# A change to a kernel

A Trainium2 kernel in Tile for eight cores. Each change is traced through the code before it is run; then its result is given, and at the end why.

## The inputs

From the reference program:

~~~python
D_MODEL = 1024
BATCH = 1
SEQ = 256
DEPTH = 1
DEC_BATCH = 1
DEC_SEQ = 512
PAST_LEN = 128
D_MIX = D_MODEL
MLA_HEADS = 8
MLA_NOPE = 64
MLA_ROPE = 32
MLA_V = 64
Q_RANK = 256
KV_RANK = 128
DIFF_HEADS = 4
DIFF_HEAD_DIM = 64
DIFF_ROT = DIFF_HEAD_DIM // 4
ROPE_THETA = 500000.0
Q_BLOCK = 128
N_GROUPS = 4
EXPERTS_PER_GROUP = 8
N_EXPERTS = N_GROUPS * EXPERTS_PER_GROUP
TOP_K_IN_GROUP = 2
EXPERT_FF = 256
EPS = 1e-6
D_DIFF_QK = DIFF_HEADS * 2 * DIFF_HEAD_DIM
D_DIFF_V = DIFF_HEADS * 2 * DIFF_HEAD_DIM
SPLIT_POINTS = (Q_RANK, Q_RANK + KV_RANK, Q_RANK + KV_RANK + MLA_ROPE,
                Q_RANK + KV_RANK + MLA_ROPE + D_DIFF_QK,
                Q_RANK + KV_RANK + MLA_ROPE + 2 * D_DIFF_QK)
D_IN = Q_RANK + KV_RANK + MLA_ROPE + 2 * D_DIFF_QK + D_DIFF_V
kernel_name = "hybrid_mla_diffattn_hmoe_encoder"
~~~

The reference program's inputs, by name, type and shape, before any split over the cores:

~~~text
x_prompt: bfloat16 [1, 256, 1024]
x_sample: bfloat16 [1, 512, 1024]
attn_norm: bfloat16 [1, 1024]
w_in: bfloat16 [1, 1024, 1952]
q_norm: bfloat16 [1, 256]
w_uq: bfloat16 [1, 256, 768]
kv_norm: bfloat16 [1, 128]
w_ukv: bfloat16 [1, 128, 1024]
diff_lq1: bfloat16 [1, 64]
diff_lk1: bfloat16 [1, 64]
diff_lq2: bfloat16 [1, 64]
diff_lk2: bfloat16 [1, 64]
diff_subln: bfloat16 [1, 128]
w_out: bfloat16 [1, 1024, 1024]
ffn_norm: bfloat16 [1, 1024]
router_group: bfloat16 [1, 1024, 4]
router_group_bias: bfloat16 [1, 4]
router_expert: bfloat16 [1, 1024, 32]
router_expert_bias: bfloat16 [1, 32]
w_gate: bfloat16 [1, 32, 1024, 256]
w_up: bfloat16 [1, 32, 1024, 256]
w_down: bfloat16 [1, 32, 256, 1024]
final_norm: bfloat16 [1024]
~~~

## The kernel

This version passes the check below. Parts that the changes do not touch are left out, as marked.

~~~python
import numpy as np
import concourse.tile as tile
import concourse.bass as bass
from concourse import mybir
C8 = ("core_a", "core_b", "hbm")
BF = mybir.dt.bfloat16
F16 = mybir.dt.float16
F32 = mybir.dt.float32
F32R = mybir.dt.float32r
ACT = mybir.ActivationFunctionType
OP = mybir.AluOpType
AX = mybir.AxisListType
GROUPS = [list(range(8))]
EPS = 1e-6
SLOTS = 388
CAP = 386
I32 = mybir.dt.int32
U16 = mybir.dt.uint16
LAMBDA_INIT = 0.8 - 0.6 * float(np.exp(-0.0))
# ... lines 20 to 24 left out
def _rope_tab(n, rot):
    half = rot // 2
    inv = 500000.0 ** (-np.arange(half, dtype=np.float32) / np.float32(half))
    ang = np.arange(n, dtype=np.float32)[:, None] * inv[None, :].astype(np.float32)
    c, s = np.cos(ang).astype(np.float32), np.sin(ang).astype(np.float32)
    return np.concatenate([c, c], 1), np.concatenate([-s, s], 1)
def kernel(tc, ins, outs):
    nc = tc.nc
    PE, DVE, ACTE, POOL, SP = nc.tensor, nc.vector, nc.scalar, nc.gpsimd, nc.sync
    cd, sd = _rope_tab(512, 16)
    pos_tiles = [np.arange(128), 128 + np.arange(128)] + [128 * j + np.arange(128) for j in range(4)]
    dcs = np.stack([np.concatenate([cd[p], sd[p]], 1) for p in pos_tiles], 1)
    cm, sm_ = _rope_tab(512, 32)
    pos_nat = np.concatenate([np.arange(256), np.arange(512)])
    mcs = np.zeros((128, 2, 768), np.float32)
    mcs[64:96, 0] = cm[pos_nat].T
    mcs[64:96, 1] = np.concatenate([-sm_[pos_nat][:, :16], sm_[pos_nat][:, 16:]], 1).T
    own = np.stack([np.concatenate([32 * r + np.arange(32), 64 * r + np.arange(64)]) for r in range(8)])
    ocs = np.concatenate([cm[own], sm_[own]], -1)
    t_dcs = nc.inline_tensor(np.ascontiguousarray(dcs.reshape(128, 192)), name="t_dcs")
    t_mcs = nc.inline_tensor(np.ascontiguousarray(mcs[64:96].reshape(32, 1536)), name="t_mcs")
    t_ocs = nc.inline_tensor(np.ascontiguousarray(ocs.reshape(768, 64)), name="t_ocs")
    t_id = nc.inline_tensor(np.eye(128, dtype=np.float32), name="t_id")
    rt = np.zeros((128, 640), np.float32)
# ... lines 49 to 55 stand in the diff
    t_rt = nc.inline_tensor(rt.astype(np.float16), name="t_rt")
    pid = nc.sync.partition_id()
    from contextlib import ExitStack
    with ExitStack() as es:
        cp = es.enter_context(tc.sbuf_pool(name="const", bufs=1))
        wp = es.enter_context(tc.sbuf_pool(name="wts", bufs=1))
        pp = es.enter_context(tc.psum_pool(name="ps", bufs=2))
        es1 = ExitStack()
        xp = es1.enter_context(tc.sbuf_pool(name="xs", bufs=2))
        ap = es1.enter_context(tc.sbuf_pool(name="act", bufs=1))
        def psum(tag, shape, dt=F32):
            return pp.tile(shape, dt, name=tag, tag=tag, bufs=1 if tag == "acc" else 2)
        dmy = pp.tile([128, 512], F32, name="dmy", tag="dmy", bufs=1)
        def warm(n, rhs):
            with tc.high_priority(-4000):
                for _ in range(n):
# ... lines 72 to 84 stand in the diff
        wd = wp.tile([128, 8, 256], BF, name="wdiff")
        xts = [ap.tile([128, 1024], BF, name=f"xt{i}") for i in range(6)]
        def xload(i):
            src = ins["x_prompt"][0, i * 128:(i + 1) * 128, :] if i < 2 else ins["x_sample"][0, (i - 2) * 128:(i - 1) * 128, :]
            SP.dma_start(out=xts[i][:], in_=src)
        SP.dma_start(out=wd[:, :, 0:64], in_=w_in_v[:, :, bass.ds(416 + pid * 64, 64)])
        SP.dma_start(out=wd[:, :, 64:128], in_=w_in_v[:, :, bass.ds(928 + pid * 64, 64)])
        SP.dma_start(out=idf[:], in_=t_id[:, :])
        xload(2)
        SP.dma_start(out=wd[:, :, 128:256], in_=w_in_v[:, :, bass.ds(1440 + (pid // 2) * 128, 128)])
# ... lines 95 to 97 left out
        SP.dma_start(out=xo[0:32, :], in_=ins["x_prompt"][0, bass.ds(pid * 32, 32), :])
        SP.dma_start(out=xo[32:96, :], in_=ins["x_sample"][0, bass.ds(pid * 64, 64), :])
        xload(5)
        SP.dma_start(out=wlat[:], in_=w_in_v[:, :, 0:416])
        xload(0)
        xload(1)
        ocst = cp.tile([96, 64], F32, name="ocst")
        SP.dma_start(out=ocst[:], in_=t_ocs[bass.ds(pid * 96, 96), :])
        dcst = cp.tile([128, 6, 32], F32, name="dcst")
        SP.dma_start(out=dcst[:], in_=t_dcs[:, :].rearrange("p (i c) -> p i c", i=6))
        mcst = cp.tile([128, 2, 768], F32, name="mcst")
        SP.dma_start(out=mcst[64:96], in_=t_mcs[:, :].rearrange("p (i c) -> p i c", i=2))
        wuq = wp.tile([128, 2, 96], BF, name="wuq")
        SP.dma_start(out=wuq[:], in_=ins["w_uq"][0].rearrange("(p k) n -> p k n", k=2))
        wukv = wp.tile([128, 128], BF, name="wukv")
        SP.dma_start(out=wukv[:], in_=ins["w_ukv"][0])
        lamv = cp.tile([128, 4, 64], BF, name="lamv")
        for j, n in enumerate(["diff_lq1", "diff_lk1", "diff_lq2", "diff_lk2"]):
            SP.dma_start(out=lamv[:, j, :], in_=ins[n][0:1, :].to_broadcast([128, 64]))
        rw = wp.tile([128, 8, 36], BF, name="rw")
        SP.dma_start(out=rw[:, :, 0:4], in_=ins["router_group"][0].rearrange("(p k) n -> p k n", k=8))
        SP.dma_start(out=rw[:, :, 4:36], in_=ins["router_expert"][0].rearrange("(p k) n -> p k n", k=8))
# ... lines 120 to 125 stand in the diff
        wg = wp.tile([128, 4, 8, 256], BF, name="wg")
        wu = wp.tile([128, 4, 8, 256], BF, name="wu")
        wdn = wp.tile([128, 4, 2, 1024], BF, name="wdn")
        rth = cp.tile([128, 640], F16, name="rth")
        SP.dma_start(out=rth[:], in_=t_rt[:, :])
        idb = cp.tile([128, 128], BF, name="idb")
        DVE.tensor_copy(idb[:], idf[:])
        idh = cp.tile([128, 128], F16, name="idh")
        DVE.tensor_copy(idh[:], idf[:])
        ones_b = cp.tile([128, 128], BF, name="ones_b")
# ... lines 136 to 141 stand in the diff
        POOL.memset(ones_f[:], 1.0)
        ones_r = cp.tile([128, 128], F32R, name="ones_r")
        DVE.tensor_copy(ones_r[:], ones_f[:])
        g = cp.tile([128, 28], F32, name="g")
        DVE.tensor_copy(g[:, 0:8], gv[:, 0:8])
        DVE.tensor_copy(g[:, 8:28], gv[:, 8:28])
        epst = cp.tile([128, 1], F32, name="epst")
        POOL.memset(epst[:], EPS)
        up1 = rth[:, 0:96]
        lp = cp.tile([128, 2, 64], F32, name="lp")
        DVE.tensor_tensor(lp[:], in0=lamv[:, 0::2, :], in1=lamv[:, 1::2, :], op=OP.mult)
        ls = cp.tile([128, 2], F32, name="ls")
        DVE.reduce_sum(ls[:], lp[:], axis=AX.X)
        le = cp.tile([128, 2], F32, name="le")
        ACTE.activation(le[:], ls[:], ACT.Exp)
        nlam = cp.tile([128, 1], F32, name="nlam")
        DVE.scalar_tensor_tensor(nlam[:], in0=le[:, 1:2], scalar=-LAMBDA_INIT, in1=le[:, 0:1], op0=OP.add, op1=OP.subtract)
        warm(30, wones[:])
        def rstd_of(out, ssq, n):
            np_ = out.shape[0]
            ACTE.activation(out, ssq, ACT.Ln, bias=epst[:np_, 0:1], scale=1.0 / n)
            ACTE.activation(out, out, ACT.Exp, scale=-0.5)
# ... lines 164 to 167 left out
        xoT = cp.tile([128, 8, 96], BF, name="xoT")
        def gained(xt, n, keep):
            tp = psum("st", [128, 8, n], BF)
            for k in range(8):
                PE.transpose(tp[:, k, :], xt[:n, k::8], idb[:n, :n])
            f = xp.tile([128, 8, n], F32, name="xf", tag="xf", bufs=1)
            DVE.tensor_tensor(f[:], in0=tp[:], in1=g[:, 0:8].unsqueeze(2).to_broadcast([128, 8, n]), op=OP.mult)
            ACTE.copy(keep[:], tp[:])
            hi = xp.tile([128, 8, n], BF, name="xh", tag="xh", bufs=1)
            ACTE.copy(hi[:], f[:])
            lo = xp.tile([128, 8, n], BF, name="xl", tag="xl", bufs=1)
            DVE.tensor_tensor(lo[:], in0=f[:], in1=hi[:], op=OP.subtract)
# ... lines 180 to 182 left out
        for k in range(8):
            ACTE.activation(wdh[:, k, :], wd[:, k, :], ACT.Copy, scale=g[:, k:k + 1])
            if k < 6:
                DVE.scalar_tensor_tensor(wdl[:, k, :], in0=wd[:, k, :], scalar=g[:, k:k + 1], in1=wdh[:, k, :], op0=OP.mult, op1=OP.subtract)
        wdf = xp.tile([128, 2, 256], F32, name="wdf", tag="xf", bufs=1)
        POOL.tensor_tensor(wdf[:], in0=wd[:, 6:8, :], in1=g[:, 6:8].unsqueeze(2).to_broadcast([128, 2, 256]), op=OP.mult)
        POOL.tensor_tensor(wdl[:, 6:8, :], in0=wdf[:], in1=wdh[:, 6:8, :], op=OP.subtract)
        qk = ap.tile([128, 6, 128], F32, name="qk")
        vdh = ap.tile([128, 6, 128], F16, name="vdh")
        vdl = ap.tile([128, 6, 128], F16, name="vdl")
# ... lines 193 to 195 left out
        qhl = ap.tile([128, 6, 128], F16, name="qhl")
        khh = ap.tile([128, 6, 128], F16, name="khh")
        kll = ap.tile([128, 6, 128], F16, name="kll")
        qT = ap.tile([128, 768], F16, name="qT")
        kTh = ap.tile([128, 768], F16, name="kTh")
        kTl = ap.tile([128, 768], F16, name="kTl")
        def xproj(i):
            tp = psum("tp", [128, 8, 128], BF)
            for k in range(8):
                PE.transpose(tp[:, k, :], xts[i][:, k::8], idb[:])
            xT = xp.tile([128, 8, 128], BF, name="xT", tag="xT", bufs=3)
            DVE.tensor_copy(xT[:], tp[:])
# ... lines 208 to 220 left out
        def qkfinish(i0, i1):
# ... lines 222 to 233 left out
            for m_, (s0, d) in enumerate([(qhl, qT), (khh, kTh), (kll, kTl)]):
                tp = psum("st", [128, n, 128], F16)
# ... lines 236 to 278 left out
        with tc.collective(replica_groups=GROUPS, shared_outs=[call[:]], sems=1) as cc:
            (recv,) = cc.sems
            inc = cc.remote_dma_broadcast_einops(call[:].rearrange("p r a b c -> p r (a b c)"), cth[:].rearrange("p a b c -> p (a b c)"), remote_sem=recv, repeat="R p f -> S p R f")
            cc.wait_inc(recv, inc, acquire=[call[:]])
# ... lines 283 to 288 left out
        def attention(nm, s_pairs, v_parts, scale, dst):
            for (c0, n) in ((256, 512), (0, 256)):
                i0, nt = c0 // 128, n // 128
                ops = psum("acc", [128, n])
                for q in range(nt):
                    i = i0 + q
                    sp = psum("mm", [128, n])
                    for j, (qo, ko, pr_) in enumerate(s_pairs):
                        PE.matmul(sp[:], lhsT=qo[pr_, i * 128:(i + 1) * 128], rhs=ko[pr_, c0:c0 + n], start=(j == 0), stop=(j == len(s_pairs) - 1))
                    mx = xp.tile([128, 4], F32, name="mx" + nm, tag="mx", bufs=3)
                    DVE.tensor_reduce(mx[:, 0:1], sp[:], axis=AX.X, op=OP.max, negate=True)
                    DVE.tensor_scalar(mx[:, 1:2], in0=mx[:, 0:1], scalar1=scale, scalar2=None, op0=OP.mult)
                    P = xp.tile([128, 512], F16, name="P" + nm, tag="P", bufs=3)
                    ACTE.activation(P[:, 0:n], sp[:], ACT.Exp, bias=mx[:, 1:2], scale=scale, accum_out=mx[:, 2:3])
                    DVE.reciprocal(mx[:, 3:4], mx[:, 2:3])
                    DVE.tensor_scalar(P[:, 0:n], in0=P[:, 0:n], scalar1=mx[:, 3:4], scalar2=None, op0=OP.mult)
                    warm(4, P[:, 0:256])
                    tp = psum("st", [128, nt, 128], F16)
                    for kt in range(nt):
                        PE.transpose(tp[:, kt, :], P[:, kt * 128:kt * 128 + 128], idh[:])
                    PT = xp.tile([128, 4, 128], F16, name="PT" + nm, tag="PT", bufs=3)
                    (ACTE.copy if q % 2 == 0 else DVE.tensor_copy)(PT[:, 0:nt, :], tp[:])
                    for kt in range(nt):
                        for j, v in enumerate(v_parts):
                            PE.matmul(ops[:, q * 128:(q + 1) * 128], lhsT=v[:, i0 + kt, :], rhs=PT[:, kt, :], start=(kt == 0 and j == 0), stop=(kt == nt - 1 and j == len(v_parts) - 1))
                f0, f1 = (0, 32) if c0 == 0 else (32, 96)
                ACTE.copy(dst[:, :, f0:f1], ops[:].rearrange("p (s f) -> p s f", s=8))
        def gated(dma, after):
            tc.add_manual_dep(dma.ins, after.ins.name, mybir.DependencyInfo(mybir.DependencyClass.Sync, mybir.DependencyReason.DATA), reason="load after exchange")
        def alltoall(dst, src):
            with tc.collective(replica_groups=GROUPS, shared_outs=[dst[:]], sems=1) as cc:
                (recv,) = cc.sems
                inc = cc.remote_dma_broadcast_einops(dst[:], src[:], remote_sem=recv, rearrange="R p S f -> S p R f")
                cc.wait_inc(recv, inc, acquire=[dst[:]])
        ALL = slice(0, 128)
        od = ap.tile([128, 8, 96], F32, name="od")
        attention("d", [(qT, kTh, ALL), (qT, kTl, ALL)], [vdh, vdl], 0.125, od)
        ed = cp.tile([128, 8, 96], F32, name="ed")
# ... lines 327 to 330 left out
        wv2 = wp.tile([128, 128], BF, name="wv2")
        DVE.tensor_copy(wv2[:, 0:64], wukv[:, 64:128])
        DVE.tensor_copy(wv2[:, 64:128], wukv[:, 64:128])
        qmh = ap.tile([96, 768], F16, name="qmh")
        qml = ap.tile([96, 768], F16, name="qml")
        kmh = ap.tile([96, 768], F16, name="kmh")
        kml = ap.tile([96, 768], F16, name="kml")
        qmf = ap.tile([96, 768], F32, name="qmf")
        qt1 = ap.tile([96, 512], F32, name="qt1")
        vmh = ap.tile([128, 6, 128], F16, name="vmh")
        vml = ap.tile([128, 6, 128], F16, name="vml")
        def cat(c0):
            return (0, 32) if c0 == 0 else (32, 96)
# ... lines 344 to 352 stand in the diff
            for j in range(2):
                for hl in range(2):
                    PE.matmul(qr[64:96, :], lhsT=wrot[:, j, :], rhs=call[:, :, hl, j, f0:f1], start=(j == 0 and hl == 0), stop=(j == 1 and hl == 1))
            for hl in range(2):
                PE.matmul(kp[:], lhsT=wukv[:, 0:64], rhs=call[:, :, hl, 2, f0:f1], start=(hl == 0), stop=(hl == 1))
            cs = slice(c0, c0 + n)
            DVE.tensor_tensor(qmf[64:96, cs], in0=qp[64:96, :], in1=mcst[64:96, 0, cs], op=OP.mult)
            DVE.tensor_tensor(qt1[64:96, 0:n], in0=qr[64:96, :], in1=mcst[64:96, 1, cs], op=OP.mult)
            ACTE.copy(qmf[0:64, cs], qp[0:64, :])
            DVE.tensor_tensor(qmf[64:96, cs], in0=qmf[64:96, cs], in1=qt1[64:96, 0:n], op=OP.add)
            DVE.tensor_copy(qmh[:, cs], qmf[:, cs])
            POOL.tensor_tensor(qml[:, cs], in0=qmf[:, cs], in1=qmh[:, cs], op=OP.subtract)
            ACTE.copy(kmh[0:64, cs], kp[:])
            DVE.tensor_tensor(kml[0:64, cs], in0=kp[:], in1=kmh[0:64, cs], op=OP.subtract)
            for hl, dstk in enumerate((kmh, kml)):
                krope = POOL.tensor_copy(dstk[64:96, cs].rearrange("p (s f) -> p s f", s=8), call[64:96, :, hl, 3, f0:f1])
                if call_seen is None:
                    call_seen = krope
                    for e in (1, 0, 2, 3):
                        gated(SP.dma_start(out=wg[:, e], in_=ins["w_gate"][0, bass.ds(pid + 8 * e, 1)].rearrange("o (p k) n -> p (o k) n", k=8)), krope)
                        gated(SP.dma_start(out=wu[:, e], in_=ins["w_up"][0, bass.ds(pid + 8 * e, 1)].rearrange("o (p k) n -> p (o k) n", k=8)), krope)
        ckn = ap.tile([128, 2, 768], F16, name="ckn")
        for hl in range(2):
# ... lines 376 to 387 stand in the diff
        dseen = DVE.scalar_tensor_tensor(of[:], in0=ed[:, 1::2, :], scalar=nlam[:, 0:1], in1=ed[:, 0::2, :], op0=OP.mult, op1=OP.add)
        for e in (1, 0, 2, 3):
            gated(SP.dma_start(out=wdn[:, e], in_=ins["w_down"][0, bass.ds(pid + 8 * e, 1)].rearrange("o (p k) n -> p (o k) n", k=2)), dseen)
        osq = cp.tile([128, 4, 96], F32R, name="osq")
        DVE.tensor_tensor(osq[:], in0=of[:], in1=of[:], op=OP.mult)
        oms = psum("mm", [128, 4 * 96])
        PE.matmul(oms[:], lhsT=ones_r[:], rhs=osq[:].rearrange("p h f -> p (h f)"), start=True, stop=True)
        ors = cp.tile([128, 4, 96], F32, name="ors")
        rstd_of(ors[:].rearrange("p h f -> p (h f)"), oms[:], 128)
        DVE.tensor_tensor(of[:], in0=of[:], in1=ors[:], op=OP.mult)
        sgl = cp.tile([128, 1], F32, name="sgl")
        DVE.tensor_scalar(sgl[:], in0=g[:, 27:28], scalar1=1.0 - LAMBDA_INIT, scalar2=None, op0=OP.mult)
# ... lines 400 to 457 stand in the diff
        DVE.tensor_reduce(gmx[:], lgs[:, 0:4], axis=AX.X, op=OP.max)
        ngm = ap.tile([96, 1], F32, name="ngm")
        DVE.tensor_scalar(ngm[:], in0=gmx[:], scalar1=-1.0, scalar2=None, op0=OP.mult)
        ge = ap.tile([96, 4], F32, name="ge")
        gs = ap.tile([96, 1], F32, name="gs")
        ACTE.activation(ge[:], lgs[:, 0:4], ACT.Exp, bias=ngm[:, 0:1], accum_out=gs[:])
        goh = ap.tile([96, 4], F32, name="goh")
        DVE.tensor_scalar(goh[:], in0=lgs[:, 0:4], scalar1=gmx[:, 0:1], scalar2=None, op0=OP.is_ge)
        wsel = ap.tile([96, 8, 4], F32, name="wsel")
        el_v = lgs[:, 4:36].rearrange("p (g e) -> p e g", g=4)
        DVE.tensor_tensor(wsel[:], in0=el_v, in1=goh[:].unsqueeze(1).to_broadcast([96, 8, 4]), op=OP.mult)
# ... lines 469 to 475 left out
        ACTE.activation(we[:], wl[:], ACT.Exp, bias=nw[:, 0:1])
        wm = ap.tile([96, 8], F32, name="wm")
        ws = ap.tile([96, 1], F32, name="ws")
        DVE.scalar_tensor_tensor(wm[:], in0=wl[:], scalar=w8[:, 1:2], in1=we[:], op0=OP.is_ge, op1=OP.mult, accum_out=ws[:])
# ... lines 480 to 485 left out
        DVE.tensor_tensor(gates[:], in0=wm[:].unsqueeze(2).to_broadcast([96, 8, 4]), in1=goh[:].unsqueeze(1).to_broadcast([96, 8, 4]), op=OP.mult)
        gl = ap.tile([96, 8, 4], F32, name="gl")
        with tc.collective(replica_groups=GROUPS, shared_outs=[gl[:]], sems=1) as cc:
            (recv,) = cc.sems
            inc = cc.remote_dma_broadcast_einops(gl[:], gates[:], remote_sem=recv, rearrange="R p S f -> S p R f")
            cc.wait_inc(recv, inc, acquire=[gl[:]])
# ... lines 492 to 494 left out
        for h in range(2):
            gp = psum("tp", [128, 4, 96])
            for c_ in range(4):
                PE.matmul(gp[:, c_, :], lhsT=wmb[:, 4 * h + c_:4 * h + c_ + 1].to_broadcast([96, 128]), rhs=idb[:96, :96], start=True, stop=True)
            ACTE.copy(gps[:, 4 * h:4 * h + 4, :], gp[:])
        gbc = ap.tile([128, 8, 96], BF, name="gbc")
        with tc.collective(replica_groups=GROUPS, shared_outs=[gbc[:]], sems=1) as cc:
            (recv,) = cc.sems
            inc = cc.remote_dma_broadcast_einops(gbc[:], gps[:], remote_sem=recv, rearrange="R p S f -> S p R f")
            cc.wait_inc(recv, inc, acquire=[gbc[:]])
        BIG = 16384.0
        M = ap.tile([96, 4, 8], F16, name="M")
        DVE.tensor_scalar(M[:], in0=gl[:].rearrange("p r g -> p g r"), scalar1=0.0, scalar2=None, op0=OP.is_gt)
        Mf = M[:].rearrange("p g r -> p (g r)")
        Mi = ap.tile([96, 32], F16, name="Mi")
        DVE.tensor_tensor_scan(Mi[:], ones_h[:96, 0:32], Mf, 0.0, op0=OP.mult, op1=OP.add)
        qp_ = psum("mm", [96, 32])
        PE.matmul(qp_[:], lhsT=up1[:96, :], rhs=Mf, start=True, stop=False)
        PE.matmul(qp_[:], lhsT=ones_h[:96, :96], rhs=Mi[:], start=False, stop=True)
        cum = psum("st", [96, 4])
        PE.matmul(cum[:], lhsT=ones_h[:96, :96], rhs=Mi[:, 7::8], start=True, stop=True)
        def region(base, yds, nm):
# ... lines 517 to 528 stand in the diff
            q3 = qp_[:].rearrange("p (g r) -> p g r", g=4)
            if base == 0:
                DVE.scalar_tensor_tensor(MA[:], in0=q3, scalar=float(CAP), in1=M[:], op0=OP.is_lt, op1=OP.mult)
            else:
                DVE.scalar_tensor_tensor(MA[:], in0=q3, scalar=float(base), in1=M[:], op0=OP.is_ge, op1=OP.mult)
            qs = ap.tile([96, 4, 8], F32, name="qs" + nm, tag="qsr")
            DVE.scalar_tensor_tensor(qs[:, 0:2, :], in0=q3[:, 0:2, :], scalar=float(1 - base) - BIG, in1=MA[:, 0:2, :], op0=OP.add, op1=OP.mult)
            DVE.scalar_tensor_tensor(qs[:, 2:4, :], in0=q3[:, 2:4, :], scalar=sR[:, 0:1], in1=MA[:, 2:4, :], op0=OP.add, op1=OP.mult)
            sl = ap.tile([96, 8], F32, name="sl" + nm, tag="slr")
            DVE.reduce_sum(sl[:], qs[:].rearrange("p g r -> p r g"), axis=AX.X)
            sli = ap.tile([96, 8], I32, name="sli" + nm, tag="slir")
            DVE.tensor_scalar(sli[:], in0=sl[:], scalar1=BIG, scalar2=None, op0=OP.add)
            lo = ap.tile([96, 8], I32, name="lo" + nm, tag="lor")
            DVE.tensor_scalar(lo[:], in0=sli[:], scalar1=15, scalar2=None, op0=OP.bitwise_and)
            hi = ap.tile([96, 8], I32, name="hi" + nm, tag="hir")
            DVE.tensor_scalar(hi[:], in0=sli[:], scalar1=4, scalar2=None, op0=OP.arith_shift_right)
            lof = ap.tile([96, 8], F16, name="lof" + nm, tag="lofr")
# ... lines 546 to 563 stand in the diff
            DVE.tensor_tensor(C6[:], in0=slz[:].unsqueeze(2).to_broadcast([96, 8, 6]), in1=rth[:96, 577:583].unsqueeze(1).to_broadcast([96, 8, 6]), op=OP.mult)
            jp = psum("st", [128, 48])
# ... lines 566 to 584 stand in the diff
            EX = [(1, 1), (0, 0), (2, 2), (3, 3)]
            hh = ap.tile([128, 2, SLOTS], BF, name="hh" + nm, tag="hhr")
            for fh in range(2):
                pg = psum("mm", [128, SLOTS])
                pu = psum("st", [128, SLOTS])
                DVE.memset(pg[:], 0.0)
                DVE.memset(pu[:], 0.0)
# ... lines 592 to 598 stand in the diff
                    ACTE.preload_act_table_set("natural_log_exp_and_others")
                sg2 = ap.tile([128, SLOTS], BF, name="sg2" + nm, tag="sg2", bufs=2)
                DVE.tensor_tensor(sg2[:], in0=sg[:], in1=gs_[:, 0:SLOTS], op=OP.mult)
                DVE.tensor_tensor(hh[:, fh, :], in0=sg2[:], in1=pu[:], op=OP.mult)
            for half in range(2):
                y = ap.tile([128, SLOTS + 1, 4], BF, name=f"y{half}" + nm, tag="yr_", bufs=2)
                POOL.memset(y[:, SLOTS, :], 0.0)
# ... lines 606 to 617 stand in the diff
        toti = ap.tile([1, 1], I32, name="toti")
        DVE.tensor_copy(toti[:], cum[0:1, 3:4])
        region(0, yd, "a")
# ... lines 621 to 660 stand in the diff
~~~

## The check

Each version is built for the chip and then run in the instruction-level simulator with its race detector on. The run must end, and the outputs must be finite and agree with the reference within bounds. A version can fail by a data race, a semaphore race, a deadlock, NaN or inf, wrong values, a read of memory that it has not written, or a refusal by the build. The simulator fills memory that was never written with NaN and refuses most reads of bytes that still belong to an earlier tile. Tile gives a tile its slot at its first write; tiles of one tag take their slots in the order in which the code first writes them, while other ready work may be reordered; a deadlock over slots is found when the kernel is built.

## Change 1, to the kernel above

~~~diff
--- before.py
+++ after.py
@@ -49,7 +49,7 @@
     ti = np.arange(96)
     rt[:96, 0:96] = (ti[:, None] < ti[None, :]).astype(np.float32) - 1.0
     rt[:, 96:224] = (np.arange(128) % 16)[None, :]
-    rt[:96, 224:424] = (np.repeat(np.arange(8) * 96, 25)[None, :] + ti[:, None])
+    rt[:96, 224:352] = (np.repeat(np.arange(8) * 96, 16)[None, :] + ti[:, None])
     rt[:, 424:449] = np.arange(25)[None, :]
     rt[:96, 449:577] = (ti[:, None] % 16 == np.arange(128)[None, :] % 16)
     rt[:96, 577:583] = (ti[:, None] // 16 == np.arange(6)[None, :])
@@ -72,13 +72,13 @@
                     PE.matmul(dmy[:, 0:rhs.shape[-1]], lhsT=ones_b[:], rhs=rhs, start=True, stop=True)
         idf = cp.tile([128, 128], F32, name="idf")
         gv = cp.tile([128, 30], BF, name="gv")
+        POOL.memset(gv[:], 0.0)
         with nc.allow_non_contiguous_dma(reason="small vectors"):
             SP.dma_start(out=gv[:, 0:8], in_=ins["attn_norm"][0].rearrange("(p k) -> p k", k=8))
             ACTE.dma_start(out=gv[:, 24:26], in_=ins["q_norm"][0].rearrange("(p k) -> p k", k=2))
             ACTE.dma_start(out=gv[:, 26:27], in_=ins["kv_norm"][0].rearrange("(p k) -> p k", k=1))
             ACTE.dma_start(out=gv[:, 27:28], in_=ins["diff_subln"][0].rearrange("(p k) -> p k", k=1))
             ACTE.dma_start(out=gv[:, 8:16], in_=ins["ffn_norm"][0].rearrange("(p k) -> p k", k=8))
-            ACTE.dma_start(out=gv[:, 16:24], in_=ins["final_norm"].rearrange("(p k) -> p k", k=8))
         ACTE.preload_act_table_set("natural_log_exp_and_others")
         w_in_v = ins["w_in"][0].rearrange("(p k) n -> p k n", k=8)
         wlat = wp.tile([128, 8, 416], BF, name="wlat")
@@ -120,6 +120,8 @@
         rb = cp.tile([96, 36], BF, name="rb")
         SP.dma_start(out=rb[:, 0:4], in_=ins["router_group_bias"][0:1, :].to_broadcast([96, 4]))
         SP.dma_start(out=rb[:, 4:36], in_=ins["router_expert_bias"][0:1, :].to_broadcast([96, 32]))
+        fng = cp.tile([96, 1024], BF, name="fng")
+        SP.dma_start(out=fng[:], in_=ins["final_norm"].rearrange("(o n) -> o n", o=1).to_broadcast([96, 1024]))
         wout = wp.tile([128, 8, 1024], BF, name="wout")
         for h in range(2):
             SP.dma_start(out=wout[:, 4 * (1 - h):4 * (1 - h) + 4, :], in_=ins["w_out"][0].rearrange("(k p) n -> p k n", p=128)[:, 4 * (1 - h):4 * (1 - h) + 4, :])
@@ -136,6 +138,8 @@
         POOL.memset(ones_b[:], 1.0)
         wones = cp.tile([128, 256], BF, name="wones")
         POOL.memset(wones[:], 1.0)
+        wones2 = cp.tile([128, 256], BF, name="wones2")
+        POOL.memset(wones2[:], 1.0)
         ones_h = cp.tile([128, 128], F16, name="ones_h")
         POOL.memset(ones_h[:], 1.0)
         ones_f = cp.tile([128, 128], F32, name="ones_f")
@@ -344,9 +348,9 @@
         call_seen = None
         for (c0, n) in REG[::-1]:
             f0, f1 = cat(c0)
-            qp = psum("mm", [96, n])
-            qr = psum("st", [96, n])
-            kp = psum("acc", [64, n])
+            qp = psum("tp", [96, n])
+            qr = psum("tp", [96, n])
+            kp = psum("tp", [64, n])
             for j in range(2):
                 for hl in range(2):
                     PE.matmul(qp[:], lhsT=wuq[:, j, :], rhs=call[:, :, hl, j, f0:f1], start=(j == 0 and hl == 0), stop=(j == 1 and hl == 1))
@@ -376,12 +380,16 @@
             for (c0, n) in REG:
                 f0, f1 = cat(c0)
                 DVE.tensor_copy(ckn[:, hl, c0:c0 + n].rearrange("p (s f) -> p s f", s=8), call[:, :, hl, 2, f0:f1])
-        for i in range(6):
-            vp = psum("st", [128, 128])
-            for hl in range(2):
-                PE.matmul(vp[:], lhsT=ckn[:, hl, 128 * i:128 * i + 128], rhs=wv2[:], start=(hl == 0), stop=(hl == 1))
-            ACTE.copy(vmh[:, i, :], vp[:])
-            DVE.tensor_tensor(vml[:, i, :], in0=vp[:], in1=vmh[:, i, :], op=OP.subtract)
+        for (i0, i1) in ((2, 6), (0, 2)):
+            vp = psum("tp", [128, i1 - i0, 128])
+            for i in range(i0, i1):
+                for hl in range(2):
+                    PE.matmul(vp[:, i - i0, :], lhsT=ckn[:, hl, 128 * i:128 * i + 128], rhs=wv2[:], start=(hl == 0), stop=(hl == 1))
+            ACTE.copy(vmh[:, i0:i1, :], vp[:])
+            DVE.tensor_tensor(vml[:, i0:i1, :], in0=vp[:], in1=vmh[:, i0:i1, :], op=OP.subtract)
+        om = ap.tile([128, 8, 96], F32, name="om")
+        K96 = slice(0, 96)
+        attention("m", [(qmh, kmh, K96), (qml, kmh, K96), (qmh, kml, K96)], [vmh, vml], float(96 ** -0.5), om)
         mxh = cp.tile([128, 8, 96], F16, name="mxh")
         mxl = cp.tile([128, 8, 96], F16, name="mxl")
         of = cp.tile([128, 4, 96], F32, name="of")
@@ -400,58 +408,61 @@
         DVE.tensor_scalar(of[:], in0=of[:], scalar1=sgl[:, 0:1], scalar2=None, op0=OP.mult)
         ACTE.copy(mxh[:, 4:8, :], of[:])
         DVE.tensor_tensor(mxl[:, 4:8, :], in0=of[:], in1=mxh[:, 4:8, :], op=OP.subtract)
-        x2 = cp.tile([128, 8, 96], F32, name="x2")
-        def outproj(kts, add, wtag):
-            for mh in range(2):
-                po = psum(wtag, [128, 4, 96])
-                for m in range(4):
-                    mm = mh * 4 + m
+        po = [psum("tp", [128, 4, 96]) for _ in range(2)]
+        def outproj(mh, kts):
+            for m in range(4):
+                mm = mh * 4 + m
+                for t in (mxh, mxl):
                     for kt in kts:
-                        for t in (mxh, mxl):
-                            PE.matmul(po[:, m, :], lhsT=wout[:, kt, mm::8], rhs=t[:, kt, :], start=(kt == kts[0] and t is mxh), stop=(kt == kts[-1] and t is mxl))
-                DVE.tensor_tensor(x2[:, mh * 4:mh * 4 + 4, :], in0=po[:], in1=add[:, mh * 4:mh * 4 + 4, :], op=OP.add)
-        outproj([4, 5, 6, 7], xoT, "acc")
-        om = ap.tile([128, 8, 96], F32, name="om")
-        K96 = slice(0, 96)
-        attention("m", [(qmh, kmh, K96), (qml, kmh, K96), (qmh, kml, K96)], [vmh, vml], float(96 ** -0.5), om)
+                        PE.matmul(po[mh][:, m, :], lhsT=wout[:, kt, mm::8], rhs=t[:, kt, :], start=(m == 0 and kt == 4 and t is mxh), stop=(m == 3 and kt == 3 and t is mxl))
+        outproj(0, [4, 5, 6, 7])
+        outproj(1, [4, 5, 6, 7])
         em = cp.tile([128, 8, 96], F32, name="em")
         alltoall(em, om)
         es1.close()
         ap = es.enter_context(tc.sbuf_pool(name="act2", bufs=1, reuse_waits="tile"))
         for par in range(2):
             rows = slice(64 * par, 64 * par + 64)
-            ACTE.copy(mxh[rows, 0:4, :], em[rows, par::2, :])
+            (ACTE.copy if par else DVE.tensor_copy)(mxh[rows, 0:4, :], em[rows, par::2, :])
+        for par in range(2):
+            rows = slice(64 * par, 64 * par + 64)
             DVE.tensor_tensor(mxl[rows, 0:4, :], in0=em[rows, par::2, :], in1=mxh[rows, 0:4, :], op=OP.subtract)
-        outproj([0, 1, 2, 3], x2, "acc")
+        x2 = ap.tile([128, 8, 96], F32, name="x2")
         t32 = ap.tile([128, 8, 96], F32, name="t32")
-        DVE.tensor_tensor(t32[:], in0=x2[:], in1=g[:, 8:16].unsqueeze(2).to_broadcast([128, 8, 96]), op=OP.mult)
         thi = ap.tile([128, 8, 96], BF, name="thi")
-        ACTE.copy(thi[:], t32[:])
         tlo = ap.tile([128, 8, 96], BF, name="tlo")
-        DVE.tensor_tensor(tlo[:], in0=t32[:], in1=thi[:], op=OP.subtract)
         xsq = ap.tile([128, 8, 96], F32R, name="xsq")
-        DVE.tensor_tensor(xsq[:], in0=x2[:], in1=x2[:], op=OP.mult)
         lg = psum("mm", [96, 36])
-        for k in range(8):
+        sb_ = psum("st", [128, 96])
+        sc_ = psum("mm", [96, 2])
+        outproj(0, [0, 1, 2, 3])
+        outproj(1, [0, 1, 2, 3])
+        for h in range(2):
+            hs = slice(4 * h, 4 * h + 4)
+            DVE.tensor_tensor(x2[:, hs, :], in0=po[h][:], in1=xoT[:, hs, :], op=OP.add)
+            ACTE.activation(xsq[:, hs, :], x2[:, hs, :], ACT.Square)
+            DVE.tensor_tensor(t32[:, hs, :], in0=x2[:, hs, :], in1=g[:, 8 + 4 * h:12 + 4 * h].unsqueeze(2).to_broadcast([128, 4, 96]), op=OP.mult)
+            for k in range(4 * h, 4 * h + 4):
+                PE.matmul(sb_[:], lhsT=ones_r[:], rhs=xsq[:, k, :], start=(k == 0), stop=(k == 7))
+            for k in range(4 * h, 4 * h + 4):
+                PE.matmul(sc_[:], lhsT=xsq[:, k, :], rhs=ones_r[:, 0:2], start=(k == 0), stop=(k == 7))
+            ACTE.copy(thi[:, hs, :], t32[:, hs, :])
+            DVE.tensor_tensor(tlo[:, hs, :], in0=t32[:, hs, :], in1=thi[:, hs, :], op=OP.subtract)
             for t in (thi, tlo):
-                PE.matmul(lg[:], lhsT=t[:, k, :], rhs=rw[:, k, :], start=(k == 0 and t is thi), stop=(k == 7 and t is tlo))
-        sb_ = psum("st", [128, 96])
-        for k in range(8):
-            PE.matmul(sb_[:], lhsT=ones_r[:], rhs=xsq[:, k, :], start=(k == 0), stop=(k == 7))
-        sc_ = psum("mm", [96, 2])
-        for k in range(8):
-            PE.matmul(sc_[:], lhsT=xsq[:, k, :], rhs=ones_r[:, 0:2], start=(k == 0), stop=(k == 7))
+                for k in range(4 * h, 4 * h + 4):
+                    PE.matmul(lg[:], lhsT=t[:, k, :], rhs=rw[:, k, :], start=(k == 0 and t is thi), stop=(k == 7 and t is tlo))
         rsb = ap.tile([128, 96], F32, name="rsb")
         rstd_of(rsb[:], sb_[:], 1024)
         rsc = ap.tile([96, 1], F32, name="rsc")
         rstd_of(rsc[:], sc_[:, 0:1], 1024)
-        tb = ap.tile([128, 96, 8], BF, name="tb")
-        DVE.tensor_tensor(tb[:].rearrange("p t k -> p k t"), in0=t32[:], in1=rsb[:].unsqueeze(1).to_broadcast([128, 8, 96]), op=OP.mult)
-        tall = ap.tile([128, 8, 96, 8], BF, name="tall", tag="tall_")
-        with tc.collective(replica_groups=GROUPS, shared_outs=[tall[:]], sems=1) as cc:
-            (recv,) = cc.sems
-            inc = cc.remote_dma_broadcast_einops(tall[:].rearrange("p r a b -> p r (a b)"), tb[:].rearrange("p a b -> p (a b)"), remote_sem=recv, repeat="R p f -> S p R f")
-            cc.wait_inc(recv, inc, acquire=[tall[:]])
+        tall = [ap.tile([128, 8, 96, 4], BF, name=f"tall{h}", tag=f"tall{h}") for h in range(2)]
+        for h in range(2):
+            tb = ap.tile([128, 96, 4], BF, name=f"tb{h}")
+            DVE.tensor_tensor(tb[:].rearrange("p t k -> p k t"), in0=t32[:, 4 * h:4 * h + 4, :], in1=rsb[:].unsqueeze(1).to_broadcast([128, 4, 96]), op=OP.mult)
+            with tc.collective(replica_groups=GROUPS, shared_outs=[tall[h][:]], sems=1) as cc:
+                (recv,) = cc.sems
+                inc = cc.remote_dma_broadcast_einops(tall[h][:].rearrange("p r a b -> p r (a b)"), tb[:].rearrange("p a b -> p (a b)"), remote_sem=recv, repeat="R p f -> S p R f")
+                cc.wait_inc(recv, inc, acquire=[tall[h][:]])
         lgs = ap.tile([96, 36], F32, name="lgs")
         DVE.scalar_tensor_tensor(lgs[:], in0=lg[:], scalar=rsc[:, 0:1], in1=rb[:], op0=OP.mult, op1=OP.add)
         gmx = ap.tile([96, 1], F32, name="gmx")
@@ -517,12 +528,6 @@
             cl = ap.tile([96, 4], F32, name="cl" + nm, tag="clr")
             DVE.tensor_scalar(cl[:], in0=cum[:], scalar1=float(-base), scalar2=0.0, op0=OP.add, op1=OP.max)
             DVE.tensor_scalar(cl[:], in0=cl[:], scalar1=float(CAP), scalar2=None, op0=OP.min)
-            wd4 = ap.tile([96, 4], F32, name="wd4" + nm, tag="wd4r")
-            DVE.tensor_scalar(wd4[:, 0:2], in0=cl[:, 0:2], scalar1=1.0, scalar2=None, op0=OP.add)
-            DVE.tensor_scalar(wd4[:, 2:4], in0=cl[:, 1:3], scalar1=cl[:, 3:4], scalar2=-1.0, op0=OP.subtract, op1=OP.mult)
-            wi = ap.tile([1, 4], I32, name="wi" + nm, tag="wir")
-            DVE.tensor_copy(wi[:, 0:2], wd4[0:1, 0:2])
-            DVE.tensor_scalar(wi[:, 2:4], in0=wd4[0:1, 2:4], scalar1=1.0, scalar2=None, op0=OP.add)
             sR = ap.tile([96, 1], F32, name="sR" + nm, tag="sRr")
             DVE.tensor_scalar(sR[:], in0=cl[:, 3:4], scalar1=-1.0, scalar2=float(SLOTS - 1 - base) - BIG, op0=OP.mult, op1=OP.add)
             MA = ap.tile([96, 4, 8], F32, name="MA" + nm, tag="MAr")
@@ -546,18 +551,32 @@
             DVE.tensor_copy(lof[:], lo[:])
             hif = ap.tile([96, 8], F16, name="hif" + nm, tag="hifr")
             DVE.tensor_copy(hif[:], hi[:])
-            A = ap.tile([96, 8, 128], F16, name="A" + nm, tag="Ar")
-            DVE.tensor_tensor(A[:], in0=rth[:96, 96:224].unsqueeze(1).to_broadcast([96, 8, 128]), in1=lof[:].unsqueeze(2).to_broadcast([96, 8, 128]), op=OP.is_equal)
+            A = ap.tile([96, 8, 16], F16, name="A" + nm, tag="Ar")
+            DVE.tensor_tensor(A[:], in0=rth[:96, 96:112].unsqueeze(1).to_broadcast([96, 8, 16]), in1=lof[:].unsqueeze(2).to_broadcast([96, 8, 16]), op=OP.is_equal)
             B = ap.tile([96, 8, 25], F16, name="B" + nm, tag="Br")
             DVE.tensor_tensor(B[:], in0=rth[:96, 424:449].unsqueeze(1).to_broadcast([96, 8, 25]), in1=hif[:].unsqueeze(2).to_broadcast([96, 8, 25]), op=OP.is_equal)
-            DVE.tensor_tensor(B[:], in0=B[:], in1=rth[:96, 224:424].rearrange("p (r c) -> p r c", r=8), op=OP.mult)
+            A2 = ap.tile([96, 8, 16], F16, name="A2" + nm, tag="A2r")
+            DVE.tensor_tensor(A2[:], in0=A[:], in1=rth[:96, 224:352].rearrange("p (r c) -> p r c", r=8), op=OP.mult)
+            ip0 = psum("mm", [16, 25])
+            for r in range(8):
+                PE.matmul(ip0[:], lhsT=A2[:, r, :], rhs=B[:, r, :], start=(r == 0), stop=(r == 7))
+            i16 = ap.tile([16, 25], F16, name="i16" + nm, tag="i16r")
+            DVE.tensor_copy(i16[:], ip0[:])
             ip = psum("mm", [128, 25])
-            for r in range(8):
-                PE.matmul(ip[:], lhsT=A[:, r, :], rhs=B[:, r, :], start=(r == 0), stop=(r == 7))
+            PE.matmul(ip[:], lhsT=rth[:16, 449:577], rhs=i16[:], start=True, stop=True)
             i4 = ap.tile([128, 25], U16, name="i4" + nm, tag="i4r")
-            DVE.tensor_scalar(i4[:], in0=ip[:], scalar1=4.0, scalar2=None, op0=OP.mult)
+            DVE.tensor_scalar(i4[:], in0=ip[:], scalar1=2.0, scalar2=None, op0=OP.mult)
             i1 = ap.tile([128, 25], U16, name="i1" + nm, tag="i1r")
             DVE.tensor_copy(i1[:], ip[:])
+            if base == 0:
+                ACTE.copy(wones2[:, 0:25], ip[:])
+                warm(34, wones2[:])
+            wd4 = ap.tile([96, 4], F32, name="wd4" + nm, tag="wd4r")
+            DVE.tensor_scalar(wd4[:, 0:2], in0=cl[:, 0:2], scalar1=1.0, scalar2=None, op0=OP.add)
+            DVE.tensor_scalar(wd4[:, 2:4], in0=cl[:, 1:3], scalar1=cl[:, 3:4], scalar2=-1.0, op0=OP.subtract, op1=OP.mult)
+            wi = ap.tile([1, 4], I32, name="wi" + nm, tag="wir")
+            DVE.tensor_copy(wi[:, 0:2], wd4[0:1, 0:2])
+            DVE.tensor_scalar(wi[:, 2:4], in0=wd4[0:1, 2:4], scalar1=1.0, scalar2=None, op0=OP.add)
             slz = ap.tile([96, 8], F32, name="slz" + nm, tag="slzr")
             DVE.tensor_scalar(slz[:], in0=sl[:], scalar1=BIG, scalar2=float(SLOTS), op0=OP.add, op1=OP.min)
             C6 = ap.tile([96, 8, 6], F16, name="C6" + nm, tag="C6r")
@@ -566,19 +585,17 @@
             PE.matmul(jp[:], lhsT=rth[:96, 449:577], rhs=C6[:].rearrange("p r c -> p (r c)"), start=True, stop=True)
             j2 = ap.tile([128, 48], U16, name="j2" + nm, tag="j2r")
             DVE.tensor_scalar(j2[:], in0=jp[:], scalar1=2.0, scalar2=None, op0=OP.mult)
-            xg = ap.tile([128, 400, 8], BF, name="xg" + nm, tag="xgr")
             gs_ = ap.tile([128, 400], BF, name="gs_" + nm, tag="gs_r")
-            tsrc = tall[:].rearrange("p r t k -> p (r t) k").bitcast(F32)
-            xgw = xg[:].bitcast(F32)
-            POOL.indirect_copy(xgw[:, 0:192, :], tsrc, i4[:, 0:12], True)
-            POOL.indirect_copy(xgw[:, 192:389, :], tsrc, i4[:, 12:25], True)
+            xg = [ap.tile([128, 400, 4], BF, name=f"xg{h}" + nm, tag=f"xg{h}r") for h in range(2)]
+            for h in range(2):
+                POOL.indirect_copy(xg[h][:].bitcast(F32)[:, 0:389, :], tall[h][:].rearrange("p r t k -> p (r t) k").bitcast(F32), i4[:, 0:25], True)
             POOL.indirect_copy(gs_[:, 0:390], gbc[:].rearrange("p r t -> p (r t)"), i1[:, 0:25], True)
             sr = []
             for j in range(4):
                 n = PE.value_load(wi[0:1, j:j + 1], min_val=1, max_val=SLOTS - 1)
                 sgn = 1 if j < 2 else -1
                 a8, a1 = PE.shape_register(2 * j), PE.shape_register(2 * j + 1)
-                PE.move_shape([a8, a1], [[(8 * sgn, n)], [(sgn, n)]])
+                PE.move_shape([a8, a1], [[(4 * sgn, n)], [(sgn, n)]])
                 sr.append((a8, a1))
             def fwd(t, j):
                 return t[:, 0:SLOTS] if j < 2 else t[:, SLOTS - 1::-1]
@@ -592,7 +609,7 @@
                 for w_, p_ in ((wg, pg), (wu, pu)):
                     for j, e in EX:
                         for k in range(8):
-                            PE.matmul(fwd(p_, j).shape_from_register(sr[j][1]), lhsT=w_[:, e, k, fh::2], rhs=fwd(xg[:, :, k], j).shape_from_register(sr[j][0]), start=(k == 0), stop=(k == 7))
+                            PE.matmul(fwd(p_, j).shape_from_register(sr[j][1]), lhsT=w_[:, e, k, fh::2], rhs=fwd(xg[k // 4][:, :, k % 4], j).shape_from_register(sr[j][0]), start=(k == 0), stop=(k == 7))
                 sg = ap.tile([128, SLOTS], BF, name="sg" + nm, tag="sg", bufs=2)
                 ACTE.activation(sg[:], pg[:], ACT.Silu)
                 if fh == 1 and base == 0:
@@ -606,12 +623,11 @@
                 for m4 in range(4):
                     m = 4 * half + m4
                     py = psum("acc" if m % 2 else "tp", [128, SLOTS])
-                    DVE.memset(py[:], 0.0)
                     for j, e in EX:
                         for fh in range(2):
                             PE.matmul(fwd(py, j).shape_from_register(sr[j][1]), lhsT=wdn[:, e, fh, m::8], rhs=fwd(hh[:, fh, :], j).shape_from_register(sr[j][1]), start=(fh == 0), stop=(fh == 1))
                     (ACTE.copy if m % 2 else DVE.tensor_copy)(y[:, 0:SLOTS, m4], py[:])
-                dstw = yds[half][:].rearrange("p r t m -> p (r t) m").bitcast(F32)
+                dstw = (yds[half] if base else yds[half][:]).rearrange("p r t m -> p (r t) m").bitcast(F32)
                 for q in range(2):
                     POOL.indirect_copy(dstw[:, 384 * q:384 * q + 384, :], y[:].bitcast(F32), j2[:, 24 * q:24 * q + 24], True)
         yd = [ap.tile([128, 8, 96, 4], BF, name=f"yd{h}") for h in range(2)]
@@ -621,40 +637,47 @@
         ENG = mybir.EngineType
         total = nc.values_load(toti[0:1, 0:1], min_val=0, max_val=768)
         with tc.If(total > CAP):
-            ydb = [ap.tile([128, 8, 96, 4], BF, name=f"ydb{h}", tag=f"yr{h}") for h in range(2)]
+            ydx = ap.tile([128, 8, 1024], BF, name="ydx", tag="fin_")
+            ydb = [ydx[:].rearrange("p a b -> p (a b)")[:, 3072 * h:3072 * h + 3072].rearrange("p (r t m) -> p r t m", r=8, m=4) for h in range(2)]
             region(CAP, ydb, "b")
             for h in range(2):
-                DVE.tensor_tensor(yd[h][:], in0=yd[h][:], in1=ydb[h][:], op=OP.add)
-        x3 = ap.tile([128, 8, 96], F32, name="x3")
+                DVE.tensor_tensor(yd[h][:], in0=yd[h][:], in1=ydb[h], op=OP.add)
+        x2t = ap.tile([96, 8, 128], F32, name="x2t")
         for h in range(2):
-            yr = ap.tile([128, 8, 96, 4], BF, name=f"yr{h}", tag=f"yr{h}")
+            xt_ = psum("st", [96, 4, 128])
+            for k in range(4):
+                PE.transpose(xt_[:, k, :], x2[:, 4 * h + k, :], idf[:])
+            ACTE.copy(x2t[:, 4 * h:4 * h + 4, :], xt_[:])
+        warm(40, yd[0][:, 0].rearrange("p t m -> p (t m)")[:, 0:256])
+        x3 = ap.tile([96, 8, 128], F32, name="x3")
+        sq = ap.tile([96, 4, 128], BF, name="sq")
+        fs = ap.tile([96, 4], F32, name="fs")
+        yt = ap.tile([96, 128, 8], BF, name="yt")
+        fngv = fng[:].rearrange("t (p k) -> t k p", k=8)
+        for h in range(2):
+            yr = ap.tile([128, 8, 96, 4], BF, name=f"yr{h}", tag=f"tall{h}")
             with tc.collective(replica_groups=GROUPS, shared_outs=[yr[:]], sems=1) as cc:
                 (recv,) = cc.sems
                 inc = cc.remote_dma_broadcast_einops(yr[:].rearrange("p r t m -> p r (t m)"), yd[h][:].rearrange("p r t m -> p r (t m)"), remote_sem=recv, rearrange="R p S f -> S p R f")
                 cc.wait_inc(recv, inc, acquire=[yr[:]])
-            pz = psum("acc", [128, 96, 4])
-            for r in range(8):
-                PE.matmul(pz[:], lhsT=idb[:], rhs=yr[:, r], start=(r == 0), stop=(r == 7))
-            DVE.tensor_tensor(x3[:, 4 * h:4 * h + 4, :], in0=pz[:].rearrange("p t m -> p m t"), in1=x2[:, 4 * h:4 * h + 4, :], op=OP.add)
-        ysq = ap.tile([128, 8, 96], F32R, name="ysq")
-        DVE.tensor_tensor(ysq[:], in0=x3[:], in1=x3[:], op=OP.mult)
-        sf = psum("st", [128, 96])
-        for k in range(8):
-            PE.matmul(sf[:], lhsT=ones_r[:], rhs=ysq[:, k, :], start=(k == 0), stop=(k == 7))
-        rsf = ap.tile([128, 96], F32, name="rsf")
-        rstd_of(rsf[:], sf[:], 1024)
-        DVE.tensor_tensor(x3[:], in0=x3[:], in1=rsf[:].unsqueeze(1).to_broadcast([128, 8, 96]), op=OP.mult)
-        yf = ap.tile([128, 8, 96], BF, name="yf")
-        DVE.tensor_tensor(yf[:], in0=x3[:], in1=g[:, 16:24].unsqueeze(2).to_broadcast([128, 8, 96]), op=OP.mult)
-        yt = ap.tile([96, 128, 8], BF, name="yt")
-        tp = psum("tp", [96, 8, 128], BF)
-        for k in range(8):
-            PE.transpose(tp[:, k, :], yf[:, k, :], idb[:])
-        DVE.tensor_copy(yt[:], tp[:].rearrange("p k q -> p q k"))
-        fin = ap.tile([96, 8, 1024], BF, name="fin", tag="tall_")
-        with tc.collective(replica_groups=GROUPS, shared_outs=[fin[:]], sems=1) as cc:
+            pz = psum("mm", [96, 4, 128])
+            for m in range(4):
+                for r in range(8):
+                    PE.matmul(pz[:, m, :], lhsT=yr[:, r, :, m], rhs=idb[:], start=(r == 0), stop=(r == 7))
+            hs = slice(4 * h, 4 * h + 4)
+            DVE.tensor_tensor(x3[:, hs, :], in0=pz[:], in1=x2t[:, hs, :], op=OP.add)
+            ACTE.activation(sq[:], x3[:, hs, :], ACT.Square, accum_out=fs[:, h:h + 1])
+            DVE.tensor_tensor(x3[:, hs, :], in0=x3[:, hs, :], in1=fngv[:, hs, :], op=OP.mult)
+        DVE.tensor_tensor(fs[:, 2:3], in0=fs[:, 0:1], in1=fs[:, 1:2], op=OP.add)
+        rstd_of(fs[:, 3:4], fs[:, 2:3], 1024)
+        ytv = yt[:].rearrange("t p k -> t k p")
+        ACTE.activation(ytv[:, 0:4, :], x3[:, 0:4, :], ACT.Copy, scale=fs[:, 3:4])
+        DVE.tensor_scalar(ytv[:, 4:8, :], in0=x3[:, 4:8, :], scalar1=fs[:, 3:4], scalar2=None, op0=OP.mult)
+        fin_ = ap.tile([128, 8, 1024], BF, name="fin", tag="fin_")
+        fin = fin_[:96]
+        with tc.collective(replica_groups=GROUPS, shared_outs=[fin], sems=1) as cc:
             (recv,) = cc.sems
-            inc = cc.remote_dma_broadcast_einops(fin[:], yt[:].rearrange("p q k -> p (q k)"), remote_sem=recv, repeat="R p f -> S p R f")
-            cc.wait_inc(recv, inc, acquire=[fin[:]])
+            inc = cc.remote_dma_broadcast_einops(fin, yt[:].rearrange("p q k -> p (q k)"), remote_sem=recv, repeat="R p f -> S p R f")
+            cc.wait_inc(recv, inc, acquire=[fin])
         SP.dma_start(out=outs[0][0].rearrange("(r p) d -> p r d", p=32), in_=fin[0:32])
         SP.dma_start(out=outs[1][0].rearrange("(r p) d -> p r d", p=64), in_=fin[32:96])
~~~

### Trace

1. Hunks in order.
- rt[224:352] becomes 16 copies of each token index, [96,128].
- gv gets a POOL memset; its final_norm DMA goes.
- fng [96,1024] is loaded.
- wones2 is set to ones.
- qp, qr and kp move to PSUM tag "tp".
- vp is grouped, [128,4,128] then [128,2,128], in "tp".
- attention "m" moves earlier.
- po becomes two "tp" tiles held across both outproj calls, and x2 moves to act2.
- lg, sb_ and sc_ interleave by halves; tb and tall split in two.
- wd4 and wi move later.
- A shrinks; A2, ip0 and i16 are new; i4 is scaled by 2.
- xg splits in two, and the register step goes from 8 to 4.
- `DVE.memset(py[:], 0.0)` goes.
- ydb becomes views of ydx (tag "fin_"), and yr takes tag tall{h}.
- The final norm becomes token-major.

2. gv: the memset covers 30 columns and the DMAs overwrite 0:16 and 24:28 in tracked order. `g[:, 8:28]` reads 16:24, which the memset wrote. Closed.

3. Three tiles qp, qr, kp on the two "tp" slots: can PE block for ever? kp takes qp's slot after `in0=qp[64:96, :]` on DVE and `ACTE.copy(qmf[0:64, cs], qp[0:64, :])`. Neither needs kp; they need qp, mcst and qmf only. The next trip's qp takes qr's slot after qt1 is formed. No cycle. Only qr[64:96] is written, and only those rows are read.

4. vp: 4·128·4 = 2048 bytes, one bank. For each i, hl=0 starts and hl=1 ends before the next i's start clears the bank's written-bits. A finished column block is never added to again, so cleared bits do it no harm.

5. po: 4·96·4 = 1536 bytes, one bank each. The start falls only on m=0, kt=4, mxh. The Trainium skill's PSUM page says that such a write clears the bits of the whole bank in the quadrants written, and later writes without it overwrite where the bit is clear. So m=1..3 begin by overwriting, and the second call with kts 0..3 adds. Stop is at m=3, kt=3, mxl. Between the calls no other "tp" tile is written. `in0=po[h][:]` releases them before gp.

6. mm/st: first writes are sb_ (st), then sc_ and lg (mm), each in its own bank. lg starts at k=0 thi and stops at k=7 tlo, the last in order. qp_ then takes sc_'s slot after rsc. No cycle.

7. Index build: slot s gives lo=s%16, hi=s//16. ip0[lo,hi] sums A2·B to one token index, at most 767, exact in F16. `lhsT=rth[:16, 449:577]` is 1 where c%16 = row, so ip repeats i16 over eight blocks of 16 partitions. For a token not in the region sl+BIG = 16384, hi = 1024, no match among 0..24. i4 = 2·index, at most 1534; tall[h] has 768 rows of 2 F32 words. 25 columns give 400 indices, at least the 389 used. On "mm", qp_ keeps one slot (region b reads it), and ip0, ip and pg use the other in turn; `DVE.tensor_copy(i16[:], ip0[:])` frees ip0 before ip. wi is now written later, yet still before `PE.value_load`.

8. xg step: `xg[k // 4][:, :, k % 4]` has 4 elements per slot, matched by `(4 * sgn, n)`. k=0 reads xg[0] column 0, k=5 reads xg[1] column 1, k=7 reads xg[1] column 3. Agrees.

9. py without its memset: do the matmuls cover all 388 columns that the copy reads? The widths are n1 = cl1+1 and n0 = cl0+1 from column 0 up, and n2 = cl3−cl1+1 and n3 = cl3−cl2+1 from column 387 down. Since cl is cumulative, n1 and n2 are the widest, and they cover cl3+2 columns together. With cl3 = 386 that is 388, complete. With cl3 = 192 (768 tokens × 2 experts over 8 cores, the average) it is 194, leaving 194 columns untouched. The eight totals sum to 1536 < 8·386, so at least one core must have a gap.

10. Who wrote those gap bytes under the name py? Nobody: the memset was the only full write, and `shape_from_register` limits each matmul to n columns. The reader is `(ACTE.copy if m % 2 else DVE.tensor_copy)(y[:, 0:SLOTS, m4], py[:])`, the full 388. For m=0 the "tp" slot last held gp, whose 384 columns are an earlier tile's. Columns 384..387 date from older tiles such as vp.

11. Would the gap values matter numerically? j2 for an unrouted token is min(16384, 388)·2, the zeroed row; routed slots lie in covered columns. So y's gap is never picked, and wrong values are unlikely. The memory check is another matter: most reads of bytes still belonging to an earlier tile are refused, a copy's among them, whatever use is made of the value.

12. Final part: xt_ is 4·128·4 = 2048 bytes, one transpose per k with F32 in and out. pz[:, m] gets lhsT yr[:, r, :, m] [128,96] and rhs idb, giving [96,128], eight adds, each m finished before the next start. Feature p·8+k matches `"t (p k) -> t k p"` and ytv. fs columns 0 and 1 are written by accum_out before the add.

13. ydx: 2·3072 = 6144 of 8192 elements. yr shares tall{h}; its last readers, both regions' gathers, come earlier in the code, and the collective writes through a tracked shared_out. warm's yd read is a tracked dependency.

14. Weighing: accumulation groups, tags and indices close. The remaining fault is the py gap, certain on some core because 1536 routed slots cannot fill eight times 386. It would be met first in region "a" at half=0, m4=0. The forecast is a refused stale read; what could still let it pass is a check that counts a register-shaped write as covering its static 388 columns.

Verdict before the run: it reads memory that it has not written, or goes out of bounds (chance of passing: 27 in 100).

### Result

The version read memory that it had not written, or went out of bounds.

~~~text
concourse.bass_interp.WorkerFailure: Worker process crashed during simulation: 1 (exit code 1), 2 (exit code 1), 3 (exit code 1), 4 (exit code 1), 5 (exit code 1), 6 (exit code 1), 7 (exit code 1), 8 (exit code 1)
Worker 1 raised RuntimeError: Attempt to read data for psum tensor tp_1678 (id: 76) accessed memory that's potentially conflicting with
- tp_1338 (line 67, id: 65)
(The other workers' errors are in this exception's `raised`, and on stderr.)
~~~

## Trying a fix

Steps 9, 10 and 14 found this. Line 67 is the allocation in `psum`. If the ids count PSUM tiles in code order, id 76 is `py` at half=0, m4=0, and id 65 is `gp` at h=0. Dropping `DVE.memset(py[:], 0.0)` set it off.

~~~diff
--- before.py
+++ after.py
@@ -624,4 +624,5 @@
                     m = 4 * half + m4
                     py = psum("acc" if m % 2 else "tp", [128, SLOTS])
+                    DVE.memset(py[:], 0.0)
                     for j, e in EX:
                         for fh in range(2):
~~~

The memset gives all 388 columns of every `py` an owner before the matmuls, on both tags and in both regions, as `pg` and `pu` already have. It adds no tile and no space, and its slot wait is on earlier readers only. The risk is in what no run has reached yet: the views of `ydx`, `yr` on the tags of `tall`, and the token-major norm. The trace found those sound. Chance of passing: 82 in 100.

The patched version passed the check.

The pass confirms that the missing clear was what stopped the build's run, and that no second fault lay behind it in this check. It removes the stale read from the code of both uses of `region`, though nothing printed shows that any core entered the second one. Since the leftover values never reach an output, the patch satisfies the check and leaves the outputs as they would have been on a chip. It gives up the part of the change that freed the `py` matmuls from waiting for a DVE write. The other hunks passed together, none was tested alone, and the patched version was not run on a chip.

## Why change 1 failed

The deciding rule is the check's own: most reads of bytes that still belong to an earlier tile are refused, a copy's among them, whatever becomes of the value. Before the change, `DVE.memset(py[:], 0.0)` wrote all the columns that the copy into `y` reads.

On a chip the gap would do no harm by the code: `j2` selects only covered slots or the zeroed row 388, so the leftover values are copied into `y` and never gathered.

The trace in hindsight. Steps 9 and 10 decided it, and both hold. The message settles the open doubt of step 14 against a pass: a register-shaped write is not credited with the columns it does not reach. All eight workers failed, where step 9 claimed a gap on at least one core; its own figures give at least five, because four cores at 386 would need 1544 of the 1536 routed slots. Only worker 1's error is printed. That the failing read is the one at half=0, m4=0 fits the count of ids in the try, which assumes that ids follow code order; no lines are left out between `gp` and that `py`, and ten PSUM allocations lie between the two. Step 10's remark that columns 384..387 date from tiles such as `vp` assumes that the lines left out between `vp` and `gp` allocate no tile of tag "tp". The patched version passed, which bears out the trace's reading of the remaining hunks as far as this check reaches.

To carry over. When a clearing write is removed from a PSUM tile, check that the remaining writes cover every column that is later read; where their widths come from registers, add up the widths at run time, not the tile's shape.
